# A change to a kernel

A Trainium2 kernel in raw Bass. Each change is traced through the code before it is run; then its result is given, and at the end why.

## The inputs

From the reference program:

~~~python
D_MODEL = 1024
BATCH = 1
SEQ = 2048
DEPTH = 1
N_MIXERS = 4
EPS = 1e-6
Q_BLOCK = 128
CHUNK = 64
ML_HEADS = 8
ML_DV = D_MODEL // ML_HEADS
ML_DQK = D_MODEL // (2 * ML_HEADS)
SB_HEADS = 16
SB_DH = D_MODEL // SB_HEADS
FX_HEADS = 16
FX_DH = D_MODEL // FX_HEADS
GLA_HEADS = 4
GLA_DK = D_MODEL // (2 * GLA_HEADS)
GLA_DV = D_MODEL // GLA_HEADS
GLA_RANK = 16
GLA_TAU = 16.0
D_FF = ((8 * D_MODEL + 3 * 256 - 1) // (3 * 256)) * 256
ML_IN = 2 * ML_HEADS * ML_DQK + 2 * ML_HEADS * ML_DV + 2 * ML_HEADS
SB_IN = 3 * SB_HEADS * SB_DH
FX_IN = 4 * FX_HEADS * FX_DH + FX_HEADS
GLA_IN = 2 * GLA_HEADS * GLA_DK + 2 * GLA_HEADS * GLA_DV + GLA_RANK
kernel_name = 'hybrid_mlstm_stickbreak_fox_gla_trunk'
_drawn_inputs = setup_inputs
def setup_inputs(seed: int = 0) -> dict:
    key = jax.random.key(seed)
    keys = jax.random.split(key, 26)
    f32 = jnp.float32
    def nrm(i, shape, scale):
        return jax.random.normal(keys[i], shape, f32) * scale
    n_ml = len(range(0, DEPTH, N_MIXERS))
    n_sb = len(range(1, DEPTH, N_MIXERS))
    n_fx = len(range(2, DEPTH, N_MIXERS))
    n_gla = len(range(3, DEPTH, N_MIXERS))
    d = D_MODEL
    ml_b_if = jnp.concatenate([
        jnp.broadcast_to(nrm(10, (n_ml, ML_HEADS), 0.1), (n_ml, ML_HEADS)),
        jnp.linspace(3.0, 6.0, ML_HEADS, dtype=f32)[None, :] + nrm(11, (n_ml, ML_HEADS), 0.1)], axis=-1)
    return {
        'x': nrm(0, (BATCH, SEQ, d), 1.0),
        'mix_norm_g': 1.0 + nrm(1, (DEPTH, d), 0.05),
        'ffn_norm_g': 1.0 + nrm(2, (DEPTH, d), 0.05),
        'ffn_w_gate': nrm(3, (DEPTH, d, D_FF), d ** -0.5),
        'ffn_w_up': nrm(4, (DEPTH, d, D_FF), d ** -0.5),
        'ffn_w_down': nrm(5, (DEPTH, D_FF, d), D_FF ** -0.5),
        'ml_w_in': nrm(6, (n_ml, d, ML_IN), d ** -0.5),
        'ml_b_if': ml_b_if,
        'ml_norm_g': 1.0 + nrm(7, (n_ml, ML_HEADS * ML_DV), 0.05),
        'ml_w_out': nrm(8, (n_ml, ML_HEADS * ML_DV, d), (ML_HEADS * ML_DV) ** -0.5),
        'sb_w_in': nrm(9, (n_sb, d, SB_IN), d ** -0.5),
        'sb_w_out': nrm(12, (n_sb, SB_HEADS * SB_DH, d), (SB_HEADS * SB_DH) ** -0.5),
        'fx_w_in': nrm(13, (n_fx, d, FX_IN), d ** -0.5),
        'fx_b_f': jnp.linspace(2.0, 5.0, FX_HEADS, dtype=f32)[None, :] + nrm(14, (n_fx, FX_HEADS), 0.1),
        'fx_q_norm_g': 1.0 + nrm(15, (n_fx, FX_DH), 0.05),
        'fx_k_norm_g': 1.0 + nrm(16, (n_fx, FX_DH), 0.05),
        'fx_w_out': nrm(17, (n_fx, FX_HEADS * FX_DH, d), (FX_HEADS * FX_DH) ** -0.5),
        'gla_w_in': nrm(18, (n_gla, d, GLA_IN), d ** -0.5),
        'gla_w_gate_up': nrm(19, (n_gla, GLA_RANK, GLA_HEADS * GLA_DK), GLA_RANK ** -0.5),
        'gla_b_gate': nrm(20, (n_gla, GLA_HEADS * GLA_DK), 0.1),
        'gla_norm_g': 1.0 + nrm(21, (n_gla, GLA_HEADS * GLA_DV), 0.05),
        'gla_w_out': nrm(22, (n_gla, GLA_HEADS * GLA_DV, d), (GLA_HEADS * GLA_DV) ** -0.5),
    }
def setup_inputs(seed=0):
    import zlib
    import numpy as np
    out = dict(_drawn_inputs(seed))
    spreads = {}
    factors = {}
    for name, (base, spread) in spreads.items():
        noise = np.random.default_rng([zlib.crc32(name.encode()), seed]).standard_normal(out[name].shape)
        drawn = base * np.exp(spread * noise) if base else spread * noise
        out[name] = jnp.asarray(drawn.astype(out[name].dtype))
    for name, factor in factors.items():
        out[name] = (out[name] * factor).astype(out[name].dtype)
    return out
~~~

## The kernel

This version passes the check below. Parts that the changes do not touch are left out, as marked.

~~~python
from contextlib import ExitStack
import concourse.bass as bass
from concourse import mybir
F32 = mybir.dt.float32
F32R = mybir.dt.float32r
BF16 = mybir.dt.bfloat16
ALU = mybir.AluOpType
ACT = mybir.ActivationFunctionType
AX_X = mybir.AxisListType.X
P = 128
D = 1024
SEQ = 2048
# ... lines 13 to 18 left out
HALVES = 2
TOK = SEQ // HALVES
TILES = TOK // P
NB = 512
TBS = TOK // NB
# ... lines 24 to 29 left out
GROUPS = FF // (2 * P)
# ... lines 31 to 34 left out
NE = 7 * GROUPS
# ... lines 36 to 53 left out
def down_load_of(kind, n):
    return next(i for i, (k, a, b, _) in enumerate(DOWN_LOADS) if k == kind and a <= n < b)
# ... lines 56 to 62 left out
def mlstm_layer(nc, x, mix_norm_g, ffn_norm_g, w_gate, w_up, w_down, w_in, b_if, norm_g, w_out, out):
    x_rows = x[0].rearrange("(t p) d -> t p d", p=P)
    out_rows = out[0].rearrange("(t p) d -> t p d", p=P)
# ... lines 66 to 70 left out
    with ExitStack() as ctx:
        def sem(name):
            return ctx.enter_context(nc.semaphore(name))
# ... lines 74 to 88 left out
        u_hi = place("u_hi", r_u, [P, TBS, KD, NB], F32R)
        u_lo = place("u_lo", r_u + 32 * KB, [P, TBS, KD, NB], F32R)
        r_v = region(TILES * HEADS * VW * 4)
        v1 = place("v1", r_v, [P, TILES, HEADS, VW], F32)
        res = place("res", r_v, [P, TILES, D], F32)
# ... lines 94 to 96 left out
        wo1 = [place("wo1_hi", r_q, [P, KD, NB], F32R), place("wo1_lo", r_q + 16 * KB, [P, KD, NB], F32R)]
# ... lines 98 to 102 left out
        x_in = [place(f"x_in{i}", at, [P, D], F32) for i, at in enumerate(x_at)]
        gain2 = place("gain2", r_a, [P, D], F32)
        xn2 = [place(f"xn2_{s}", r_a + 4 * KB * (s + 1), [P, D], F32) for s in range(2)]
        r_b = region(16 * KB)
        raw = [place(f"raw{s}", r_b + 8 * KB * s, [P, KD, 2 * P], F32) for s in range(2)]
        r_c = region(28 * KB + HEADS * VW * 4)
        cols = place("cols", r_c, [P, TOK], F32)
        negm = place("negm", r_c + 4 * KB, [P, TOK], F32R)
        wint = place("wint", r_c + 8 * KB, [P, TOK], F32R)
        t0 = place("t0", r_c + 12 * KB, [HEADS, TOK], F32)
        t1 = place("t1", r_c + 16 * KB, [HEADS, TOK], F32)
        t2 = place("t2", r_c + 20 * KB, [HEADS, TOK], F32)
        t3 = place("t3", r_c + 24 * KB, [HEADS, TOK], F32)
        t4 = place("t4", r_c + 28 * KB, [HEADS, TOK], F32)
        if_w = place("if_w", r_c + 12 * KB, [P, KD, P], F32R)
        raw_first = place("raw_first", r_c + 24 * KB, [P, KD, 2 * P], F32)
        v_st = place("v_st", r_c, [P, 2, NB], F32)
        dmat = place("dmat", r_c + 12 * KB, [P, HEADS, P], F32)
        hrow = place("hrow", r_c + 16 * KB, [P, HEADS, DV], F32)
        qkc = place("qkc", r_c + 20 * KB, [P, QK_BLOCKS, P], F32)
        kw = place("kw", r_c + 24 * KB, [P, HEADS, DQK], F32)
        qw = place("qw", r_c + 26 * KB, [P, 4, P], F32)
        num = place("num", r_c + 28 * KB, [P, HEADS, VW], F32)
        wo0 = [place("wo0_hi", r_c, [P, KD, NB], F32R), place("wo0_lo", r_c + 16 * KB, [P, KD, NB], F32R)]
        wo = [wo0, wo1]
        wo_raw = [place("wo0_raw", r_c + 16 * KB, [P, KD, NB], F32), place("wo1_raw", r_q + 16 * KB, [P, KD, NB], F32)]
        t23_op = place("t23_op", r_c, [P, 2, 2, 4, NB], F32R)
        t4_op = place("t4_op", r_v, [P, 4, 2, 4, P], F32R)
        raw_f = [[place(f"raw_f{f}{s}", (r_b if f == 0 else r_q + 24 * KB) + 4 * KB * s, [P, KD, P], F32)
                  for s in range(2)] for f in range(2)]
        ring_at = [r_b + 8 * KB, r_b + 12 * KB, r_a + 12 * KB, r_q, r_q + 4 * KB, r_q + 8 * KB, r_q + 12 * KB]
        ring = [place(f"ring{i}", at, [P, 2, NB], F32R) for i, at in enumerate(ring_at)]
        kept_at = [[r_v + (16 + 2 * i) * KB for i in range(7)],
                   [r_q + (16 + 2 * i) * KB for i in range(4)] + [r_a + 2 * KB * i for i in range(3)]]
        kept = [[place(f"kept{b}_{i}", at, [P, NB], F32) for i, at in enumerate(kept_at[b])] for b in range(2)]
        g_in = [place(f"g_in{i}", r_b + 2 * KB * i, [P, NB], F32) for i in range(4)]
        def blocks(name, *runs):
            ats = [at + 2 * KB * i for at, n in runs for i in range(n)]
            return [place(f"{name}_{n}", at, [P, NB], F32) for n, at in enumerate(ats)]
        down = {"B11": blocks("b11", (r_u, 4), (r_u + 32 * KB, 4), (r_u + 8 * KB, 3)),
                "B22": blocks("b22", (r_u + 14 * KB, 1), (r_u + 40 * KB, 4), (r_u + 16 * KB, 4), (r_u + 48 * KB, 2)),
                "B12": blocks("b12", (r_c, 11)),
                "B21": blocks("b21", (r_u + 52 * KB, 2), (r_u + 24 * KB, 4), (r_u + 56 * KB, 4), (r_c + 22 * KB, 1))}
        state = small("state", [P, 4, VW])
        colt = small("colt", [P, TILES, 72])
        ident = small("ident", [P, P])
        ident_b = small("ident_b", [P, P], BF16)
        pick = small("pick", [P, HEADS, P], F32R)
        mask = small("mask", [P, 4, P], BF16)
        not_first = small("not_first", [HEADS, TOK], BF16)
        if_raw = small("if_raw", [P, KD, 2 * HEADS])
        bias = small("bias", [P, 1])
        head_g = small("head_g", [P, HEADS])
        m_end = small("m_end", [HEADS, 1])
        m_prev = small("m_prev", [HEADS, TILES])
        nm_end = small("nm_end", [HEADS, TILES])
        dec = small("dec", [P, 4])
        nv = small("nv", [P, 2, 8])
        eps = small("eps", [P, 1])
        junk_at = region(2 * KB)
        junk = place("junk", junk_at, [P, D], BF16)
        t2_rows = place("t2_rows", junk_at, [P, NB], F32)
        hv = small("hv", [P, 10, HEADS])
        assert top[0] <= nc.sbuf_usable_end, (top[0], nc.sbuf_usable_end)
        pick_src = place("pick_src", r_q, [P, HEADS, P], F32)
        ps = ctx.enter_context(nc.psum_tensor("ps", [P, 8, NB], F32))
        ops_hbm = nc.dram_tensor("ops_hbm", [HALVES, 7, GROUPS, P, NB], F32, kind="Internal").ap()
        h_hbm = nc.dram_tensor("h_hbm", [SEQ // P, P, D], F32, kind="Internal").ap()
        def banks(b, n=1):
            return ps[:, b:b + n, :].rearrange("p b n -> p (b n)")
        EPS_SET, IDENT_SET, PICK_SET, CONST_SET = 1, 3, 6, 12
        x_loaded = [sem(f"x_loaded{s}") for s in range(7)]
        gain_loaded = sem("gain_loaded")
        if_loaded = sem("if_loaded")
        raw_loaded = [sem(f"raw_loaded{s}") for s in range(2)]
        wo_loaded = [sem(f"wo_loaded{s}") for s in range(2)]
        raw_f_loaded = [[sem(f"raw_f_loaded{f}{s}") for s in range(2)] for f in range(2)]
        down_loaded = [sem(f"down_loaded{i}") for i in range(len(DOWN_LOADS))]
        g_loaded = [sem(f"g_loaded{i}") for i in range(4)]
        ops_stored = [sem(f"ops_stored{b}") for b in range(2)]
        h_stored = [sem(f"h_stored{i}") for i in range(TILES)]
        res_loaded = [sem(f"res_loaded{s}") for s in range(4)]
        bias_loaded = sem("bias_loaded")
        out_stored = sem("out_stored")
        const_pool = sem("const_pool")
        const_dve = sem("const_dve")
        prep_done = sem("prep_done")
        pool_passed = sem("pool_passed")
        dve_passed = sem("dve_passed")
        sp_passed = sem("sp_passed")
        ssq_done = sem("ssq_done")
        var_done = sem("var_done")
        lnv_done = sem("lnv_done")
        rstd0_done = sem("rstd0_done")
        rstd_step = sem("rstd_step")
        xn_done = sem("xn_done")
        xt_done = sem("xt_done")
        uhi_done = sem("uhi_done")
        ulo_done = sem("ulo_done")
        split_hi = sem("split_hi")
        split_lo = sem("split_lo")
        if_hi_done = sem("if_hi_done")
        if_lo_done = sem("if_lo_done")
        if_done = sem("if_done")
        proj_done = sem("proj_done")
        qk_kept = sem("qk_kept")
        v_staged = sem("v_staged")
        vt_done = sem("vt_done")
        v_kept = sem("v_kept")
        gate_dve = sem("gate_dve")
        gate_act = sem("gate_act")
        colt_turned = sem("colt_turned")
        colt_kept = sem("colt_kept")
        qkc_ready = sem("qkc_ready")
        wint_spread = sem("wint_spread")
        darg_done = sem("darg_done")
        k_turned = sem("k_turned")
        dmat_done = sem("dmat_done")
        dec_done = sem("dec_done")
        qw_done = sem("qw_done")
        kw_done = sem("kw_done")
        s_done = sem("s_done")
        sd_done = sem("sd_done")
        upd_done = sem("upd_done")
        n_done = sem("n_done")
        num_kept = sem("num_kept")
        state_done = sem("state_done")
        sq_done = sem("sq_done")
        post_step = sem("post_step")
        hln_done = sem("hln_done")
        hrs_done = sem("hrs_done")
        h_done = sem("h_done")
        h_turned = sem("h_turned")
        ht_kept = sem("ht_kept")
        o_step = sem("o_step")
        o_gated = sem("o_gated")
        hg0_done = sem("hg0_done")
        hg1_done = sem("hg1_done")
        wohi_done = sem("wohi_done")
        wolo_done = sem("wolo_done")
        hghi_done = sem("hghi_done")
        hglo_done = sem("hglo_done")
        outp_done = sem("outp_done")
        res_added = sem("res_added")
        t_made = sem("t_made")
        turned2 = sem("turned2")
        op_hi_done = sem("op_hi_done")
        op_lo_done = sem("op_lo_done")
        w_summed = sem("w_summed")
        w_hi_done = sem("w_hi_done")
        w_lo_done = sem("w_lo_done")
        fed = sem("fed")
        kept_act = sem("kept_act")
        kept_dve = sem("kept_dve")
        t_summed = sem("t_summed")
        e_hi_done = sem("e_hi_done")
        ea_lo_done = sem("ea_lo_done")
        e_lo_done = sem("e_lo_done")
        drained = sem("drained")
        added = sem("added")
        quad_done = sem("quad_done")
        def past(count):
            return count + 1
        def start_at_one(engine, *counters):
            for counter in counters:
                engine.sem_inc(counter, 1)
        def tile_of(i):
# ... lines 270 to 322 left out
        def _(sp):
            def load_out(jj):
                for s in range(2):
                    rows = slice(4 * s, 4 * s + 4)
                    sp.dma_start(wo_raw[jj][:, rows, :], w_out_k[:, rows, NB * jj:NB * jj + NB])\
                        .then_inc(wo_loaded[s], 16)
            def load_pair(p, s):
                sp.dma_start(raw[s][:, :, :], w_in_k[:, :, bass.ds(p * 2 * P, 2 * P)]).then_inc(raw_loaded[s], 16)
            def load_feed(n, f, s):
                w = w_gate_k if s == 0 else w_up_k
                sp.dma_start(raw_f[f][s][:, :, :], w[:, :, bass.ds(n * (2 * P) + f * P, P)])\
                    .then_inc(raw_f_loaded[f][s], 16)
            for h in range(HALVES):
                def load_x(hh, i):
                    slot, _ = x_slot(hh, i)
                    sp.dma_start(x_in[slot][:, :], x_rows[hh * TILES + i]).then_inc(x_loaded[slot], 16)
                def load_gain1():
                    sp.dma_start(gain1[:, :], mix_norm_g[0:1, :].partition_broadcast(P)).then_inc(gain_loaded, 16)
                def load_first():
                    sp.dma_start(raw_first[:, :, :], w_in_k[:, :, 0:2 * P]).then_inc(raw_loaded[0], 16)
                if h == 0:
# ... lines 344 to 346 left out
                        load_x(0, i)
                    load_first()
                    for i in range(4, 7):
                        load_x(0, i)
                    sp.wait_ge(xt_done, past(1))
                    load_x(0, 7)
                sp.wait_ge(if_lo_done, past(h))
                sp.dma_start(if_raw[:, :, :], w_in_k[:, :, BLOCKS * P:BLOCKS * P + 2 * HEADS]).then_inc(if_loaded, 16)
                sp.wait_ge(drained, past(h * NE))
                load_pair(1, 1)
                with sp.Fori(1, VB // 4) as j:
                    for s in range(2):
                        sp.wait_ge(split_lo, past(h * SP_ + 4 * j + 2 * s - 2))
                        load_pair(2 * j + s, s)
                with sp.Fori(0, TILES) as c:
                    for s in range(2):
                        sp.wait_ge(split_lo, past(h * SP_ + 2 * c + (VB - 1 + s)))
                        sp.dma_start(raw[s][:, :, 0:P], w_in_k[:, :, bass.ds((QK_BLOCKS + s) * P + c * (2 * P), P)])\
                            .then_inc(raw_loaded[s], 16)
                for p in range(2):
                    sp.wait_ge(split_lo, past(h * SP_ + OB - 1 + p))
                    load_pair((BLOCKS - O_BLOCKS) // 2 + p, p)
                sp.wait_ge(h_turned, past(h * 8 + 8))
                load_out(0)
                for p in range(2, 4):
                    sp.wait_ge(split_lo, past(h * SP_ + OB + 2 * p - 2))
                    load_pair((BLOCKS - O_BLOCKS) // 2 + p, p % 2)
                sp.wait_ge(split_lo, past(h * SP_ + UNITS - 2))
                load_feed(0, 0, 0)
                load_feed(0, 0, 1)
                sp.wait_ge(proj_done, past(h * PJ + PJ))
                sp.dma_start(gain2[:, :], ffn_norm_g[0:1, :].partition_broadcast(P)).then_inc(gain_loaded, 16)
                sp.wait_ge(hglo_done, h * 8 + 8)
                load_out(1)
                sp.wait_ge(outp_done, past(h * 16 + 16))
                load_feed(0, 1, 0)
                load_feed(0, 1, 1)
                with sp.Fori(1, GROUPS) as n:
                    for f in range(2):
                        for s in range(2):
                            sp.wait_ge(w_lo_done, h * NF + n * 14 + (11 + 2 * f + s - 14))
                            load_feed(n, f, s)
                def load_down(i):
                    kind, a, b, _ = DOWN_LOADS[i]
                    cols_ = slice(NB, 2 * NB) if kind[2] == "2" else slice(0, NB)
                    for n in range(a, b):
                        sp.dma_start(down[kind][n][:, :], w_down_k[2 * n + (kind[1] == "2"), :, cols_])\
                            .then_inc(down_loaded[i], 16)
                def load_g(e):
                    if e >= 4:
                        sp.wait_ge(ea_lo_done, past(h * NE + e - 3))
                    sp.dma_start(g_in[e % 4][:, :], ops_hbm[h, STORED.index(DRAIN[e // GROUPS]), e % GROUPS])\
                        .then_inc(g_loaded[e % 4], 16)
                for i, (_, _, _, after) in enumerate(DOWN_LOADS):
                    if i in LOAD_AT:
                        continue
                    sp.wait_ge(fed, h * NF + (NF - 14 + after))
                    load_down(i)
                    if i == 1:
                        sp.wait_ge(w_lo_done, h * NF + (NF - 2))
                        sp.wait_ge(ops_stored[0], h * 672 + 560)
                        sp.wait_ge(ops_stored[1], h * 560 + 448)
                        for e in range(4):
                            load_g(e)
                for e in range(4, NE):
                    if e == GROUPS - 2:
                        sp.wait_ge(ops_stored[1], h * 560 + 560)
                    if e == GROUPS - 1:
                        sp.wait_ge(ops_stored[0], h * 672 + 672)
                    load_g(e)
                    for i, at in LOAD_AT.items():
                        if at == e:
                            sp.wait_ge(fed, h * NF + NF)
                            load_down(i)
                    if h + 1 < HALVES and 30 <= e < 37:
                        load_x(h + 1, e - 30)
                        if e == 30:
                            load_gain1()
                    if h + 1 < HALVES and e == 60:
                        load_first()
# ... lines 427 to 432 stand in the diff
            nc.gpsimd.memset(ident[:, :], 0.0).then_inc(const_pool, 1)
            pool.wait_ge(const_pool, 2)
            nc.gpsimd.affine_select(out=ident[:, :], in_=ident[:, :], compare_op=ALU.not_equal, fill=1.0, base=0,
                                    pattern=[[-1, P]], channel_multiplier=1).then_inc(const_pool, 1)
            nc.gpsimd.memset(pick_src[:, :, :], 0.0).then_inc(const_pool, 1)
            for row in (0, 32):
                pool.wait_ge(const_pool, 4 + (1 if row else 0))
                nc.gpsimd.affine_select(out=pick_src[:, :, :], in_=pick_src[:, :, :], compare_op=ALU.not_equal,
                                        fill=1.0, base=-row, pattern=[[-1, HEADS], [0, P]], channel_multiplier=1)\
                    .then_inc(const_pool, 1)
            nc.gpsimd.memset(mask[:, :, :], 0.0).then_inc(const_pool, 1)
            nc.gpsimd.memset(not_first[:, :], 1.0).then_inc(const_pool, 1)
            nc.gpsimd.memset(m_end[:, :], 0.0).then_inc(const_pool, 1)
            nc.gpsimd.memset(state[:, :, :], 0.0).then_inc(const_pool, 1)
            pool.wait_ge(const_pool, 10)
            nc.gpsimd.affine_select(out=mask[:, :, :], in_=mask[:, :, :], compare_op=ALU.is_ge, fill=MASKED, base=0,
                                    pattern=[[0, 4], [1, P]], channel_multiplier=-1).then_inc(const_pool, 1)
            nc.gpsimd.memset(not_first[:, :].rearrange("p (c t) -> p c t", t=P)[:, :, 0:1], 0.0)\
                .then_inc(const_pool, 1)
            def clear_rows():
                nc.gpsimd.memset(if_w[:, :, :].bitcast(F32), 0.0).then_inc(prep_done, 1)
                nc.gpsimd.memset(cols[:, :], 0.0).then_inc(prep_done, 1)
                for tile in (negm, wint):
                    nc.gpsimd.memset(tile[:, :].bitcast(F32), 0.0).then_inc(prep_done, 1)
            def set_ones():
                nc.gpsimd.memset(v1[:, :, :, DV:VW], 1.0).then_inc(prep_done, 1)
            clear_rows()
            set_ones()
            for row, first in ((0, 0), (32, HEADS)):
                pool.dma_start(bias[row:row + HEADS, :], b_if[0, first:first + HEADS].rearrange("(p a) -> p a", a=1))\
                    .then_inc(bias_loaded, 16)
            pool.dma_start(head_g[:, :], norm_g[0].rearrange("(h p) -> p h", p=P),
                           allow_slow_non_contiguous=True).then_inc(bias_loaded, 16)
            for h in range(HALVES):
                def squares(c):
                    pool.wait_ge(num_kept, h * 16 + c * 2 + 2)
                    pool.wait_ge(h_turned, past(h * 8 + c))
                    nc.gpsimd.tensor_tensor(hrow[:, :, :], num[:, :, 0:DV], num[:, :, 0:DV], ALU.mult)\
                        .then_inc(sq_done, 1)
                with pool.Fori(0, TILES) as c:
                    squares(c)
                pool.wait_ge(hg1_done, past(h * 8 + 8))
                pool.sem_inc(pool_passed, 1)
                for q in range(4):
                    pool.dma_start(res[:, 2 * q:2 * q + 2, :],
                                   x_rows[bass.ds(h * TILES + 2 * q, 2)].rearrange("t p d -> p t d"))\
                        .then_inc(res_loaded[q], 16)
                for i in range(TILES):
                    pool.wait_ge(res_added, h * 16 + 8 + i + 1)
                    pool.sem_inc(pool_passed, 1)
                    pool.dma_start(h_hbm[h * TILES + i], res[:, i, :]).then_inc(h_stored[i], 16)
                def store_group(n, b, is_second=False):
                    base = h * (14 * GROUPS) + n * 14
                    for kind, kept_in, after in (("P1", 1, 3), ("P4", 5, 6), ("P5", 2, 10), ("P6", 0, 11), ("P7", 4, 12),
                                                 ("P2", 6, 13), ("P3", 3, 14)):
                        pool.wait_ge(kept_dve, base + after)
                        pool.sem_inc(pool_passed, 1)
                        pool.dma_start(ops_hbm[h, STORED.index(kind), bass.ds(n, 1)].rearrange("a p n -> (a p) n"),
                                       kept[b][kept_in][:, :]).then_inc(ops_stored[b], 16)
# ... lines 492 to 499 stand in the diff
                def store_out(first, half, after, rows=2):
                    cols_ = slice(half * NB, half * NB + NB)
                    for a, i in enumerate(range(first, first + 4, rows)):
                        pool.wait_ge(added, past(h * 16 + after + a + 1))
                        pool.sem_inc(pool_passed, 1)
                        pool.dma_start(out_rows[bass.ds(h * TILES + i, rows), :, cols_].rearrange("t p d -> p t d"),
                                       res[:, i:i + rows, cols_]).then_inc(out_stored, 16)
                store_out(0, 1, 6)
                store_out(4, 1, 8)
                store_out(0, 0, 10)
                if h + 1 < HALVES:
# ... lines 511 to 522 stand in the diff
                s = nv[:, i[1], :]
                nc.scalar.activation(junk, src, ACT.Square, accum_out=s[:, 0:1]).then_inc(ssq_done, 1)
                act.wait_ge(ssq_done, i[0] + 1)
                nc.scalar.activation(s[:, 2:3], s[:, 0:1], ACT.Ln, scale=1.0 / D, bias=eps[:, 0:1])\
                    .then_inc(lnv_done, 1)
                act.wait_ge(lnv_done, i[0] + 1)
                nc.scalar.activation(s[:, 3:4], s[:, 2:3], ACT.Exp, scale=-0.5).then_inc(rstd0_done, 1)
            def norm_hi(i, cols_, bank):
                act.wait_ge(xt_done, past(i + 1))
                t, now = cols_
                nc.scalar.copy(u_hi[:, t, :, now], banks(bank, 2).rearrange("p (k t) -> p k t", k=KD))\
                    .then_inc(uhi_done, 1)
            def split_block(h, b):
                act.wait_ge(proj_done, past(h * PJ + groups_until(max(0, b - 1))))
                s, at, n = raw_of(b)
                act.wait_ge(raw_loaded[s], h * (16 * RAW) + 16 * (n + 1))
                src = raw_first if b < 2 else raw[s]
                nc.scalar.copy(wp_hi[b % 2][:, :, :], src[:, :, at:at + P]).then_inc(split_hi, 1)
            def norm1_sum(h, i):
                slot, count = x_slot(h, i)
                act.wait_ge(x_loaded[slot], count)
                if i >= 2:
                    act.wait_ge(xn_done, h * XT + i - 1)
                norm_sum((h * XT + i, i % 2), x_in[slot][:, :], junk[:, :])
            def norm1_hi(h, i):
                norm_hi(h * TILES + i, tile_of(i), (0 if h else 4) + 2 * (i % 2))
            def split_beside(h, c, s):
                act.wait_ge(proj_done, past(h * PJ + c * 2 + (groups_until(VB) + 1 - s)))
                act.wait_ge(raw_loaded[s], h * (16 * RAW) + c * 16 + 16 * (RAW_VB + 2 - s))
                nc.scalar.copy(wp_hi[s][:, :, :], raw[s][:, :, 0:P]).then_inc(split_hi, 1)
            def split_out(h, jj, s):
                act.wait_ge(wo_loaded[s], h * 32 + 16 * (jj + 1))
                rows = slice(4 * s, 4 * s + 4)
                nc.scalar.copy(wo[jj][0][:, rows, :], wo_raw[jj][:, rows, :]).then_inc(wohi_done, 1)
            start_at_one(act, qk_kept, v_staged, ht_kept, o_gated)
            act.wait_ge(const_pool, EPS_SET)
            for h in range(HALVES):
                if h == 0:
                    nc.scalar.preload_act_table_set("natural_log_exp_and_others")
                    for i in range(TILES):
                        norm1_sum(0, i)
                        if i == 4:
                            split_block(0, 0)
                        if i == 6:
                            split_block(0, 1)
                        if i >= 1:
                            norm1_hi(0, i - 1)
                    norm1_hi(0, TILES - 1)
                else:
                    act.wait_ge(drained, past(h * NE))
                    split_block(h, 1)
                act.wait_ge(if_loaded, h * 16 + 16)
                act.wait_ge(prep_done, h * 5 + 1)
                nc.scalar.copy(if_w[:, :, :].rearrange("p k (a c) -> p k a c", c=32)[:, :, 0:2, 0:HEADS],
                               if_raw[:, :, :].rearrange("p k (a c) -> p k a c", a=2)).then_inc(if_hi_done, 1)
                def gate_part(b):
                    if b == 1:
                        act.wait_ge(gate_dve, h * 13 + 3)
                        nc.scalar.activation(t2[:, :], t2[:, :], ACT.Exp).then_inc(gate_act, 1)
                        act.wait_ge(gate_act, h * 7 + 1)
                        nc.scalar.activation(t2[:, :], t2[:, :], ACT.Ln, bias=1.0).then_inc(gate_act, 1)
                    if b == 3:
                        act.wait_ge(gate_dve, h * 13 + 8)
                        nc.scalar.activation(cols[64:64 + HEADS, :], t3[:, :], ACT.Exp, scale=-1.0)\
                            .then_inc(gate_act, 1)
                        nc.scalar.copy(negm[0:HEADS, :], t4[:, :]).then_inc(gate_act, 1)
                        act.wait_ge(gate_dve, h * 13 + 11)
                        nc.scalar.activation(t2[:, :], t2[:, :], ACT.Exp).then_inc(gate_act, 1)
                        nc.scalar.activation(cols[32:32 + HEADS, :], t0[:, :], ACT.Exp).then_inc(gate_act, 1)
                        act.wait_ge(gate_act, h * 7 + 5)
                        nc.scalar.copy(wint[0:HEADS, :], t2[:, :]).then_inc(gate_act, 1)
                def keep_qk(b, t, n):
                    act.wait_ge(proj_done, past(h * PJ + n + 1))
                    nc.scalar.mul(qk[:, b, t * NB:t * NB + NB], banks(2 * (b % 2) + t),
                                  1.0 if b < 4 else float(DQK) ** -0.5).then_inc(qk_kept, 1)
                act.wait_ge(const_dve, 1)
                keep_qk(0, 0, 0)
                keep_qk(1, 0, 1)
                keep_qk(0, 1, 2)
                split_block(h, 2)
# ... lines 603 to 654 left out
                def sigmoid_kept(j, bank):
                    sigmoid(j, bank, qk[:, bass.ds(j, 1), 0:NB].rearrange("p a n -> p (a n)"))
# ... lines 657 to 730 left out
                for i in range(TILES):
# ... lines 732 to 736 left out
                    norm_sum((h * XT + TILES + i, i % 2), res[:, i, :], xn2[i % 2][:, :])
# ... lines 738 to 750 left out
                def drain_hi(e):
                    n, kind = e % GROUPS, DRAIN[e // GROUPS]
                    act.wait_ge(g_loaded[e % 4], h * (16 * len(range(e % 4, NE, 4))) + 16 * (e // 4) + 16)
                    if e < 3:
                        act.wait_ge(fed, h * NF + (NF - 14 + 7 + e + 1))
                    else:
                        act.wait_ge(drained, past(h * NE + e - 2))
# ... lines 758 to 814 left out
                if h + 1 < HALVES:
                    nc.scalar.preload_act_table_set("natural_log_exp_and_others")
                for e in range(3, NE):
                    drain_hi(e)
                    if h + 1 < HALVES:
# ... lines 820 to 826 left out
        def _(dve):
# ... lines 828 to 855 left out
            def norm1_rows(h, i):
                if i == 0:
                    dve.wait_ge(gain_loaded, h * 32 + 16)
                    dve.sem_inc(dve_passed, 1)
# ... lines 860 to 872 left out
            start_at_one(dve, split_lo, if_lo_done, h_done, ulo_done, v_kept, state_done, sd_done, hg1_done,
                         ea_lo_done, e_lo_done, added)
# ... lines 875 to 877 left out
            for h in range(HALVES):
# ... lines 879 to 1055 left out
                def gate_heads(i, t, sig):
                    return nc.vector.scalar_tensor_tensor(
                        out=hg[:, i, t * NB:t * NB + NB].rearrange("p (c n) -> p c n", n=P),
# ... lines 1059 to 1066 left out
                def gate_first(head):
                    dve.wait_ge(o_gated, past(h * 16 + head + 1))
                    gate_heads(head, 0, qk[:, head, 0:NB]).then_inc(hg0_done, 1)
# ... lines 1070 to 1087 left out
                def add_out(a, i, jj):
# ... lines 1089 to 1091 left out
                    nc.vector.tensor_tensor(res[:, i, jj * NB:jj * NB + NB], banks(out_bank(a, jj)),
                                            res[:, i, jj * NB:jj * NB + NB], ALU.add).then_inc(res_added, 1)
# ... lines 1094 to 1134 left out
                def norm2_rows(i):
                    if i < 4:
                        dve.wait_ge(h_stored[i], h * 16 + 16)
                    dst = res[:, i, :] if i < 4 else xn2[i % 2][:, :]
                    norm_rows((h * XT + TILES + i, i % 2), res[:, i, :], gain2[:, :], dst)
                def make_t(i):
                    p = i - 4
                    made = h * 16 + 4 * p
                    first, second = res[:, p, 0:NB], res[:, p, NB:D]
                    now_first, now_second = xn2[i % 2][:, 0:NB], xn2[i % 2][:, NB:D]
# ... lines 1145 to 1218 left out
                def drain_lo(e):
                    drain_sum(e + 2)
                    dve.wait_ge(e_hi_done, h * (2 * NE) + 2 * e + 1)
                    nc.vector.tensor_tensor(ring[e % 3][:, 1, :], g_in[e % 4][:, :], ring[e % 3][:, 0, :].bitcast(F32),
                                            ALU.subtract).then_inc(ea_lo_done, 1)
                    dve.wait_ge(e_hi_done, h * (2 * NE) + 2 * e + 2)
# ... lines 1225 to 1229 left out
                def add_product(i):
# ... lines 1231 to 1233 left out
                    for j in range(4) if i == 6 else (0, 2):
                        if i == 6 and j < 3:
                            dve.wait_ge(quad_done, h * 3 + j + 1)
                        else:
                            dve.wait_ge(drained, past(h * NE + i * GROUPS + GROUPS))
# ... lines 1239 to 1241 left out
                        rows = res[:, first + j:first + j + n, half * NB:half * NB + NB]
                        nc.vector.tensor_tensor(rows, ps[:, bank + j:bank + j + n, :], rows, ALU.add).then_inc(added, 1)
# ... lines 1244 to 1294 left out
                for e in range(3, NE):
# ... lines 1296 to 1298 left out
                    if h + 1 < HALVES:
# ... lines 1300 to 1307 left out
        def _(pe):
            def three_passes(out_, steps):
                n = len(steps)
                for k, (wh, wl, mh, ml) in enumerate(steps):
# ... lines 1312 to 1329 left out
            start_at_one(pe, outp_done, h_turned, proj_done, xt_done, vt_done, drained)
            pe.wait_ge(const_pool, IDENT_SET)
            for h in range(HALVES):
# ... lines 1333 to 1350 left out
                else:
# ... lines 1352 to 1357 left out
                    pe.wait_ge(added, past(h * 16))
# ... lines 1359 to 1537 left out
                def turn_unit(n):
# ... lines 1539 to 1541 left out
                    if n < 4:
                        pe.wait_ge(xn_done, h * XT + TILES + n + 1)
                        turn_rows(res[:, n, :], bank, turned2)
# ... lines 1545 to 1548 left out
                    if part == 0:
                        turn_four(res[:, p, 0:NB], bank)
                        last = turn_four(rows[:, NB:D], bank + 1)
                    elif part == 1:
                        turn_four(t2_rows[:, :], bank)
                        last = turn_four(rows[:, 0:NB], bank + 1)
                    else:
                        last = turn_four(res[:, p, NB:D], bank)
# ... lines 1557 to 1621 left out
                def drain(e):
# ... lines 1623 to 1626 left out
                    pe.wait_ge(e_lo_done, past(h * NE + e + 1))
                    if n == 0 and i >= 2:
                        pe.wait_ge(added, past(h * 16 + 2 * i - 2))
                    fresh = kind in ("P1", "P5", "P2")
                    for j in range(4):
# ... lines 1632 to 1638 left out
                        if e == NE - 1 and j < 3:
                            last.then_inc(quad_done, 1)
                    last.then_inc(drained, 1)
                pe.wait_ge(kept_dve, h * (14 * GROUPS) + 14 * (GROUPS - 1))
                for e in range(NE):
                    if e == GROUPS:
                        pe.wait_ge(kept_dve, h * (14 * GROUPS) + 14 * GROUPS)
                    if h + 1 < HALVES and e >= TURN_AT:
                        if e == TURN_AT:
                            pe.wait_ge(added, past(h * 16 + 12))
# ... lines 1649 to 1653 left out
def kernel(**inputs):
# ... lines 1655 to 1664 left out
    for i, (shape, dtype) in enumerate(_OUTS):
# ... lines 1666 to 1671 left out
~~~

## The check

Each version is built for the chip and then run in the instruction-level simulator with its race detector on. The run must end, and the outputs must be finite and agree with the reference within bounds. A version can fail by a data race, a semaphore race, a deadlock, NaN or inf, wrong values, a read of memory that it has not written, or a refusal by the build. The simulator fills memory that was never written with NaN and refuses most reads of bytes that still belong to an earlier tile.

## Change 1, to the kernel above

~~~diff
--- before.py
+++ after.py
@@ -184,6 +184,7 @@
         res_loaded = [sem(f"res_loaded{s}") for s in range(4)]
         bias_loaded = sem("bias_loaded")
         out_stored = sem("out_stored")
+        last_stored = sem("last_stored")
         const_pool = sem("const_pool")
         const_dve = sem("const_dve")
         prep_done = sem("prep_done")
@@ -427,6 +428,11 @@
                     if h + 1 < HALVES and e == 72:
                         sp.wait_ge(xt_done, past((h + 1) * TILES + 1))
                         load_x(h + 1, 7)
+            for a, i in enumerate(range(4, TILES)):
+                sp.wait_ge(added, past((HALVES - 1) * 16 + 12 + a + 1))
+                sp.dma_start(out_rows[(HALVES - 1) * TILES + i, :, 0:NB], res[:, i, 0:NB]).then_inc(last_stored, 16)
+            sp.wait_ge(out_stored, HALVES * 160 - 64)
+            sp.wait_ge(last_stored, 64)
         @block.gpsimd
         def _(pool):
             nc.gpsimd.memset(eps[:, :], EPS).then_inc(const_pool, 1)
@@ -492,8 +498,9 @@
                 groups_in_turn(pool, store_group)
                 pool.wait_ge(ops_stored[0], h * 672 + 672)
                 pool.wait_ge(fed, h * NF + NF)
-                pool.sem_inc(pool_passed, 1)
                 for q in range(4):
+                    pool.wait_ge(drained, past(h * NE + 3 * q))
+                    pool.sem_inc(pool_passed, 1)
                     pool.dma_start(res[:, 2 * q:2 * q + 2, :],
                                    h_hbm[bass.ds(h * TILES + 2 * q, 2)].rearrange("t p d -> p t d"))\
                         .then_inc(res_loaded[q], 16)
@@ -511,12 +518,11 @@
                     pool.wait_ge(e_lo_done, past(h * NE + NE))
                     pool.sem_inc(pool_passed, 1)
                     clear_rows()
-                store_out(4, 0, 12, 1)
-                pool.wait_ge(out_stored, h * 160 + 160)
-                pool.sem_inc(pool_passed, 1)
                 if h + 1 < HALVES:
+                    store_out(4, 0, 12, 1)
+                    pool.wait_ge(out_stored, h * 160 + 160)
+                    pool.sem_inc(pool_passed, 1)
                     set_ones()
-            pool.wait_ge(out_stored, HALVES * 160)
         @block.scalar
         def _(act):
             def norm_sum(i, src, junk):
~~~

### Trace

1. The hunks in order.
   - Hunk 1 adds one semaphore, `last_stored`.
   - Hunk 2, at the end of the SP stream and after its `for h` loop: four waits on `added`, each followed by a DMA of `res[:, i, 0:NB]` to `out_rows`, for i = 4..7. Then come final waits on `out_stored` and `last_stored`.
   - Hunk 3, on Pool: the reload of `res` from `h_hbm` gains a wait on `drained` per quarter, and `pool_passed` moves into the loop.
   - Hunk 4, on Pool: `store_out(4, 0, 12, 1)`, the wait for `h * 160 + 160` and its `pool_passed` now run only when a next half exists. The closing wait on `HALVES * 160` goes.

2. Constants. `D_FF` is (8959 // 768) * 256 = 2816, so `GROUPS` = 2816 / 256 = 11 and `NE` = 77. `TILES` = 8 and `HALVES` = 2. `start_at_one(pe, ..., drained)` and `start_at_one(dve, ..., added)` put both counters at 1, which is the +1 in `past`.

3. Does one more semaphore fit? The Trainium skill gives 256 per NeuronCore. The printed list has roughly 100 single names and about 33 in lists, plus `len(DOWN_LOADS)`, whose definition is left out. The down blocks number 4 x 11, so even one load per block stays under 256. What the runtime reserves of the 256 on the core is not shown, but one extra name likely fits.

4. SP waits on `added`. `add_product` increments once per loop value: products 0 to 5 use `(0, 2)`, two each, giving 12; product 6 uses `range(4)`, giving 4. That is 16 per half. In half 1 the counter begins at 17. SP's trips:
   - a = 0, i = 4: `past(16 + 12 + 0 + 1)` = 30, which is 1 + 16 + 13, the first add of product 6.
   - a = 1, i = 5: 31.
   - a = 3, i = 7: 33, the final total.

   These equal the values of the removed call `store_out(4, 0, 12, 1)` with `rows=2` replaced by 1: i = 4, 5, 6, 7 and after = 12. The definition of `first` for product 6 is in left-out lines, but the mapping of count to row is the same one used by Pool for half 0, which still runs it.

5. Shapes. `out_rows` is "t p d", so `out_rows[8 + i, :, 0:NB]` is [128, 512]; `res[:, i, 0:NB]` is [128, 512]. Both are F32 if `out` is, as in Pool's copy, and SP's queue cannot cast. `out_rows` indexes 12..15 of 16. In bounds. SP already writes and reads HBM and SBUF in such plain copies, so operand and engine are legal.

6. Is `res` free of another writer while SP's DMAs read it? Only DVE adds write `res` at this stage, and row i's add has completed at the awaited count. Could a later add touch the same row and half? The remaining adds 14 to 16 of product 6 go to `first + j` with later j. After half 1 nothing follows: `set_ones` (v1 lies over `res`) and `clear_rows` are under `if h + 1 < HALVES`. The reload `res` DMA by Pool must precede the add; the read-modify-write of `res` by DVE needs the loaded rows. Its `res_loaded` wait is in left-out lines, and the change does not touch them.

7. Do SP's stores overlap Pool's stores in DRAM? Half 1 on Pool keeps `store_out(0, 1, 6)` (rows 0..3, columns 512..1023), `store_out(4, 1, 8)` (rows 4..7, same columns), and `store_out(0, 0, 10)` (rows 0..3, columns 0..511). SP takes rows 4..7, columns 0..511. Disjoint, and together the whole half.

8. Final counts. Each `store_out` with two rows per DMA issues 2, so three calls give 6 x 16 = 96; the one-row call gives 4 x 16 = 64; half 0 totals 160. Half 1 now totals 96, so the sum is 256. SP's wait is `HALVES * 160 - 64` = 256, exact. `last_stored` is 4 x 16 = 64, also exact. Both waits ask for the full sum of every DMA issued so far, so the skill's warning about several in-flight DMAs sharing one semaphore and an intermediate value does not bite. Pool's own wait at 160 in half 0 comes before half 1 issues any output store, again a full sum.

9. Removed waits in half 1. The wait at `h * 160 + 160` protected `set_ones`, which does not run in half 1. The final `HALVES * 160` wait kept the run alive until the outputs landed; SP's closing pair takes its place. No output DMA is left unawaited.

10. Hunk 3: can `drained` waits on Pool make a cycle? Values for half 0 are past(0) = 1, past(3) = 4, past(6) = 7, past(9) = 10; for half 1, 78, 81, 84, 87. So the last quarter is issued once nine of 77 drains are done. Does any of drains 0..8 need `res`? `drain(e)` waits `e_lo_done`, and its `added` wait needs `n == 0 and i >= 2`, where `i` is presumably the product, thus e >= 22. The first product's add waits `past(h * NE + 0 + 11)` = 12, so DVE must already be able to supply eleven drains before it; a `res_loaded` wait placed in that add comes after drain 9's work. The lines of `add_product` that would hold it are left out. ACT's `drain_hi` waits on `g_loaded`, `fed` and `drained`; SP feeds `g_in` from `ops_hbm`, already stored before this point in Pool's order. No printed edge returns to the reload.

11. Does the later reload lose an order? `ops_stored[0]` (kept[0] lies in r_v + 16 KB and up, over `res`) and `fed` (t4_op over r_v, and PE turns of `res`) both stay ahead of the loop. The new waits only add ordering. `h_hbm` rows were stored long before; the matching wait on `h_stored` is printed for DVE as `dve.wait_ge(h_stored[i], h * 16 + 16)` for i < 4, and the rest is left out, but the later DMA gets no weaker order than the earlier one.

12. `pool_passed` count changes: three more increments per half here, and in half 1 the increments of hunk 4 vanish. No printed line waits on it. Each Pool DMA still has a `sem_inc` between wait and issue.

13. Could SP's tail hold back something others need? It follows the whole `for h` loop, so every load SP owes has been issued. Its waits depend on DVE's final adds, which depend on PE's last drains, not on SP's tail.

14. Weighing. The riskiest new access is SP's read of `res[:, i, 0:NB]`, closed by `sp.wait_ge(added, past((HALVES - 1) * 16 + 12 + a + 1))`, which matches 30 to 33. The remaining risk lies in unprinted waiters: one on `res_loaded` ahead of drain 9, or one on `pool_passed`. No fault follows from the printed lines; the forecast is that the version passes.

Verdict before the run: it passes the check (chance of passing: 88 in 100).

### Result

The version passed the check. It also gave the right result on a Trainium2 chip.

## Why change 1 passed

A near version failed with a semaphore race:

~~~text
SemaphoreRace: SP (I-872) increments semaphore 147:out_stored from 256 to 272 and is not ordered after Pool (I-16546)'s wait for it >= 256, which can be met by Pool (I-1505) (incremented it to 176), Pool (I-1508) (incremented it to 192), Pool (I-1511) (incremented it to 208), Pool (I-1514) (incremented it to 224), Pool (I-1517) (incremented it to 240), Pool (I-1520) (incremented it to 256) and also by Pool (I-1508) (incremented it to 192), Pool (I-1511) (incremented it to 208), Pool (I-1514) (incremented it to 224), Pool (I-1517) (incremented it to 240), Pool (I-1520) (incremented it to 256) and this update: on hardware the wait may pass after either.
~~~

From that version to this one:

~~~diff
--- before.py
+++ after.py
@@ -185,4 +185,5 @@
         bias_loaded = sem("bias_loaded")
         out_stored = sem("out_stored")
+        last_stored = sem("last_stored")
         const_pool = sem("const_pool")
         const_dve = sem("const_dve")
@@ -430,6 +431,7 @@
             for a, i in enumerate(range(4, TILES)):
                 sp.wait_ge(added, past((HALVES - 1) * 16 + 12 + a + 1))
-                sp.dma_start(out_rows[(HALVES - 1) * TILES + i, :, 0:NB], res[:, i, 0:NB]).then_inc(out_stored, 16)
-            sp.wait_ge(out_stored, HALVES * 160)
+                sp.dma_start(out_rows[(HALVES - 1) * TILES + i, :, 0:NB], res[:, i, 0:NB]).then_inc(last_stored, 16)
+            sp.wait_ge(out_stored, HALVES * 160 - 64)
+            sp.wait_ge(last_stored, 64)
         @block.gpsimd
         def _(pool):
~~~

The easiest place to break was the output count, now split over two queues. In this version every increment of `out_stored` comes from Pool: ten stores in half 0 give 160, and six in half 1 add 96, which brings it to 256. SP's four stores go to `last_stored`, 64 in all. `sp.wait_ge(out_stored, HALVES * 160 - 64)` and `sp.wait_ge(last_stored, 64)` each need every increment of their semaphore, so no other set of stores can meet them.

The near version put SP's stores on `out_stored` through `.then_inc(out_stored, 16)`. The message names Pool's wait for 256: six Pool updates (176 to 256) meet it, but so do five of those plus SP's update to 272. SP's update is ordered neither after that wait nor after all six updates that the wait counts, so a pass would not prove Pool's stores landed. No printed Pool line waits for 256; the instruction is likely added by the build at the end of Pool's stream. `then_inc(last_stored, 16)` removes the second set. The deciding rule is the message's: a wait must not be reachable by different increments. The Trainium skill's DMA page supports it: in-flight DMAs sharing a semaphore can fill each other's count.

The stored rows themselves are held by `added` 30 to 33.

The trace in hindsight. Step 8 decided it: 96 + 160 = 256 and 64, each the full sum of its semaphore. It never tried SP's stores on `out_stored`, the fault the near run shows.

Step 3 is false: "roughly 100 single names"; the printed single names come to 81 before the new one. Step 12 is false: "Each Pool DMA still has a `sem_inc` between wait and issue"; the `bias` and `head_g` loads have none. Step 5 is false in "SP already writes and reads HBM and SBUF": every SP DMA printed in the kernel before the change loads from HBM into SBUF, so the new stores are the first printed SP DMAs that write HBM.

Steps 4, 10 and 11 rested partly on left-out lines: `first` in `add_product`, a `res_loaded` wait, later `h_stored` waits. The run ended with right values and no race, which settles those doubts for the run.

To carry over. When some of a queue's DMAs move to another engine, check whether both engines still increment one semaphore, and whether any wait on it could be met by another mix of their increments.
